# A change to a kernel

A Trainium2 kernel in raw Bass. Each change is traced through the code before it is run; then its result is given, and at the end why.

## The inputs

From the reference program:

~~~python
D_MODEL = 2048
BATCH = 1
SEQ = 256
DEPTH = 2
CHUNK = 64
N_MIXERS = 3
EPS = 1e-6
DA_HEAD_DIM = 128
DA_HEADS = D_MODEL // (2 * DA_HEAD_DIM)
DA_VALUE_DIM = 2 * DA_HEAD_DIM
Q_BLOCK = 128
S5_GROUP = 16
S5_GROUPS = D_MODEL // S5_GROUP
S5_STATE = 64
S5_DT_MIN = 0.001
S5_DT_MAX = 0.1
RET_QK_DIM = 256
RET_HEADS = D_MODEL // RET_QK_DIM
RET_V_DIM = 2 * RET_QK_DIM
ROPE_BASE = 10000.0
D_FF = 4 * D_MODEL
N_A = (DEPTH + N_MIXERS - 1) // N_MIXERS
N_B = (DEPTH + N_MIXERS - 2) // N_MIXERS
N_C = DEPTH // N_MIXERS
F32 = jnp.float32
DEPTH_2 = 1
FOX_HEAD_DIM = 128
FOX_WIDTH = D_MODEL // 2
FOX_HEADS = FOX_WIDTH // FOX_HEAD_DIM
RWKV_HEAD_DIM = 64
RWKV_WIDTH = D_MODEL // 2
RWKV_HEADS = RWKV_WIDTH // RWKV_HEAD_DIM
DECAY_LORA = max(32, int(round(D_MODEL ** 0.5 * 1.8 / 32)) * 32)
AAA_LORA = max(32, int(round(D_MODEL ** 0.5 * 1.8 / 32)) * 32)
RMS_EPS = 1e-6
GN_EPS = 64e-5
L2_EPS = 1e-12
FOX_COLS = sum(FOX_SIZES)
RWKV_COLS = sum(RWKV_SIZES)
def setup_inputs(seed=0):
    out = dict(first_inputs(seed))
    for name, value in second_inputs(seed + 1).items():
        if name != "x":
            out[name + "_2"] = value
    return out
def setup_inputs(seed=0):
    import zlib
    import numpy as np
    out = dict(_drawn_inputs(seed))
    spreads = {}
    factors = {'a_subln': 3.411,
     'b_a_re': 64.0,
     'b_a_im': 30.12,
     'b_log_dt': 36.576,
     'b_b_re': 41.192,
     'b_b_im': 44.288,
     'b_c_re': 42.984,
     'b_c_im': 45.912,
     'fox_forget_bias_2': 21.92,
     'rwkv_w2_2': 4.965,
     'rwkv_a0_2': 5.784,
     'rwkv_r_k_2': 3.746,
     'rwkv_ln_w_2': 4.389,
     'rwkv_ln_b_2': 8.0}
    for name, (base, spread) in spreads.items():
        noise = np.random.default_rng([zlib.crc32(name.encode()), seed]).standard_normal(out[name].shape)
        drawn = base * np.exp(spread * noise) if base else spread * noise
        out[name] = __import__('jax').numpy.asarray(drawn.astype(out[name].dtype))
    for name, factor in factors.items():
        out[name] = (out[name] * factor).astype(out[name].dtype)
    return out
~~~

## The kernel

This version passes the check below. Parts that the changes do not touch are left out, as marked.

~~~python
import math
from contextlib import ExitStack
import concourse.bass as bass
from concourse import mybir
F32 = mybir.dt.float32
F32R = mybir.dt.float32r
ALU = mybir.AluOpType
ACT = mybir.ActivationFunctionType
AX = mybir.AxisListType.X
P = 128
S = 256
MT = S // P
D = 2048
KT = D // P
NW = 512
UK = 2
UNITS = KT // UK
# ... lines 18 to 21 left out
SPLIT = 4
QT = D // NW
GROUPS = KT // 2
# ... lines 25 to 37 left out
R_HD = 64
R_HEADS = H1 // R_HD
# ... lines 40 to 45 left out
TC = 64
# ... lines 47 to 126 left out
def rwkv_steps():
# ... lines 128 to 141 left out
    for m in range(MT):
# ... lines 143 to 145 left out
        dve += [(name, m, k) for k in range(2) for name in ("gi", "x0", "xi")] + [("xt", m, k) for k in range(2)]
# ... lines 147 to 194 left out
def build(nc, I, out):
    with ExitStack() as ctx:
        def sb(name, shape, dt=F32):
            return ctx.enter_context(nc.sbuf_tensor(name, shape, dt))
        def sem(name):
            return ctx.enter_context(nc.semaphore(name))
        regions = {}
        def area(name, kib):
            base = (nc.sbuf_base + 31) // 32 * 32
            sb(name, [P, kib * 256])
            regions[name] = (base, kib * 1024)
        def at(region, offset_kib, name, shape, dt=F32):
            base, size = regions[region]
            nbytes = 4 * math.prod(shape[1:])
            assert offset_kib * 1024 + nbytes <= size, (name, offset_kib, nbytes, size)
            return nc.alloc_sbuf_tensor_at(name, shape, dt, offset=base + int(offset_kib * 1024))
        X = sb("X", [P, MT, D])
        raw = sb("raw", [P, RAW, UK, NW])
        wH = sb("wH", [P, SPLIT, UK, NW], F32R)
        wL = sb("wL", [P, SPLIT, UK, NW], F32R)
        area("stg", 8)
        area("low", 2)
        area("gain", 8)
        stg = at("stg", 0, "stgs", [P, 2, MT, NW])
        gain = at("gain", 0, "gains", [P, D])
        area("xt", 32)
        area("hid", 32)
# ... lines 222 to 227 stand in the diff
        gain2 = at("mix", 16, "gain2", [P, D])
        qT = at("hid", 0, "qT", [P, KT, S])
        kT = at("hid", 16, "kT", [P, KT, S])
        va = at("mix", 0, "va", [P, MT, D])
        oa = at("mix", 16, "oa", [P, MT, D])
        ms = at("mix", 32, "ms", [P, 2, 2, S])
        pd = at("mix", 36, "pd", [P, 2, S])
        pT = at("mix", 38, "pT", [P, 2, MT, P])
        osq = at("mix", 40, "osq", [P, DA_VD])
        subg = at("mix", 41, "subg", [P, DA_VD])
        lamv = at("mix", 42, "lamv", [P, 4, DA_HD])
        lamp = at("mix", 44, "lamp", [P, 2, DA_HD])
        sb_b = at("mix", 0, "sb_b", [P, 2, S5_P, S5_C])
        sb_bb = at("mix", 8, "sb_bb", [P, S5_C, 2, S5_P])
        sb_c = at("mix", 16, "sb_c", [P, 2, KT, 2, S5_P])
        sb_t = at("mix", 32, "sb_t", [P, S5_P, S5_C])
        sv = at("gain", 0, "sv", [P, 22, S5_P])
        pks = at("gain", 5.5, "pks", [P, 3, 2, S5_P])
        gA = at("mix", 0, "gA", [P, S5_C, 2, S5_P])
        sb_t2 = at("mix", 32, "sb_t2", [P, S5_C, S5_P])
        bT = at("mix", 16, "bT", [P, 2, KT, 2, S5_P])
        cT = at("mix", 36, "cT", [P, S5_PAIRS, 2, S5_C])
        bpad = at("mix", 0, "bpad", [P, S5_PAIRS, 2, 2, S5_C])
        FW = at("mix", 16, "FW", [P, S5_HP, 2, 5 * S5_C])
# ... lines 252 to 256 left out
        skT = at("gain", 5, "skT", [P, KT])
# ... lines 258 to 265 left out
        gt = at("xt", 0, "gt", [P, 3, 4, 2, S5_P])
        rt = at("xt", 6, "rt", [P, 4, 4, 2, S5_N])
        ft = at("xt", 14, "ft", [P, 3, 4, 2, S5_L * S5_C])
        ut = at("xt", 20, "ut", [P, 4, 4, S5_N])
        up = at("xt", 24, "up", [P, 2, 2 * P])
        dd = at("xt", 26, "dd", [P, 3, 4, S5_N])
# ... lines 272 to 274 left out
        zz = at("stg", 0, "zz", [P, 2, 2, 4, S5_N])
        xs = at("stg", 4, "xs", [P, 2, 2, 4, S5_N])
# ... lines 277 to 307 left out
        A4 = [at("xt", 8 + 16 * e, f"A4{e}", [P, 8, 4, TC]) for e in range(2)]
        XG = [at("stg", 4 * k, f"XG{k}", [P, 8, 2, TC]) for k in range(2)]
# ... lines 310 to 380 left out
        rs_by = small[:, 124:132].rearrange("p (m s) -> p m s", m=MT)
        rs4 = small[:, 132:136]
        ident = sb("ident", [P, P])
        dmask = sb("dmask", [P, P])
        acc = [[ctx.enter_context(nc.psum_tensor(f"acc{a}{m}", [P, NW], F32)) for m in range(MT)] for a in range(2)]
        tp = [ctx.enter_context(nc.psum_tensor(f"tp{b}", [P, 2, S], F32)) for b in range(2)]
        wk = [ctx.enter_context(nc.psum_tensor(f"wk{b}", [P, 2, S], F32)) for b in range(2)]
        raw_in = [sem(f"raw_in{j}") for j in range(RAW)]
        high_done = sem("high_done")
        split_done = sem("split_done")
        unit_used = sem("unit_used")
        acc_free = sem("acc_free")
        gain_first = [sem(f"gain_first{q}") for q in range(QT)]
        gain_spread = sem("gain_spread")
        ones_set = sem("ones_set")
        gain_in = sem("gain_in")
        x_in = [sem(f"x_in{q}") for q in range(QT)]
        ssum_done = sem("ssum_done")
        sumsq_done = sem("sumsq_done")
        std_done = sem("std_done")
        rstd_done = sem("rstd_done")
        scale_done = sem("scale_done")
        scale_own = sem("scale_own")
        x2_done = sem("x2_done")
        xn_done = sem("xn_done")
# ... lines 406 to 412 stand in the diff
        const_b = sem("const_b")
        mask_step = sem("mask_step")
        lam_in = sem("lam_in")
        lam_step = sem("lam_step")
        lam_exp = sem("lam_exp")
        d_pe, d_act, d_dve = sem("d_pe"), sem("d_act"), sem("d_dve")
        out_done = sem("out_done")
        s5_in = sem("s5_in")
        s5_act = sem("s5_act")
        s5_step = sem("s5_step")
        s5_pool = sem("s5_pool")
        s5_turn = sem("s5_turn")
        s5_back = sem("s5_back")
        s5_out = sem("s5_out")
        g_out = [sem(f"g_out{e}") for e in range(S5_L - 1)]
        s5_cin = sem("s5_cin")
        s5_bin = sem("s5_bin")
        powers_out = sem("powers_out")
        kernels_out = sem("kernels_out")
        phases_out = [sem("phases_out0"), sem("phases_out1")]
        powr_out = sem("powr_out")
        powr_in = sem("powr_in")
        rs_made = sem("rs_made")
        rs_summed = sem("rs_summed")
        rs_in = sem("rs_in")
# ... lines 438 to 466 left out
        block = ctx.enter_context(nc.Block())
        @block.sync
        def _(sp):
            t = Tally()
            def load(c, j, src, wide=False):
                sp.wait_ge(split_done, c * UNITS + (j + 1))
                dst = raw[:, j % RAW]
                if wide:
# ... lines 475 to 483 left out
            def stream_mlp(w1, w2):
# ... lines 485 to 487 left out
                with sp.Fori(0, FB) as b:
                    for c in range(4):
                        for j in range(UNITS):
                            load(b * 8 + (c0 + c), j, w1v[j % HALF][:, :, bass.ds(b * D + (2 * c + j // HALF) * S, S)], wide=True)
# ... lines 492 to 591 left out
        @block.gpsimd
        def _(pool):
# ... lines 594 to 657 left out
            def s5_tables():
# ... lines 659 to 676 left out
                wide = [P, S5_C // 4, S5_P]
                ar, ai = sv[:, 19].unsqueeze(1).broadcast_to(wide), sv[:, 12].unsqueeze(1).broadcast_to(wide)
# ... lines 679 to 800 left out
            def previous_tokens():
                for n in range(8):
                    par = 1 - n % 2
                    pool.wait_ge(acc_free, 2 * (SECOND_FILL + 8 + n) + 6)
                    pool.wait_ge(shift_out, 2 * n + 1)
                    pool.dma_start(prev[1:P], stg[0:P - 1, par]).then_inc(prev_in, 16)
                    pool.dma_start(prev[0:1, 1], stg[P - 1:P, par, 0]).then_inc(prev_in, 16)
# ... lines 808 to 849 left out
        @block.tensor
        def _(pe):
            t = Tally()
            def product(c, fill, par, aH, aL, mid=None, first=None, n=NW, between=None, slots=SLOTS):
                pe.wait_ge(acc_free, fill * 2 + 2)
                for j in range(UNITS):
                    if j == HALF and mid is not None:
                        mid()
                    if first is not None:
                        first(j)
                    if between is not None and j in slots:
                        between(slots.index(j))
                    pe.wait_ge(high_done, c * UNITS + (j + 1))
                    for u in range(UK):
                        k = j * UK + u
                        for m in range(MT):
                            rows, bank = slice(m * P, m * P + P), acc[par][m][:, 0:n]
                            nc.tensor.matmul(bank, aH[:, k, rows], wH[:, j % SPLIT, u, 0:n], start=k == 0, stop=False)
                            nc.tensor.matmul(bank, aL[:, k, rows], wH[:, j % SPLIT, u, 0:n], start=False, stop=False)
                    pe.wait_ge(split_done, c * UNITS + (j + 1 + RAW))
                    for u in range(UK):
                        k = j * UK + u
                        for m in range(MT):
                            rows, bank = slice(m * P, m * P + P), acc[par][m][:, 0:n]
                            last = nc.tensor.matmul(bank, aH[:, k, rows], wL[:, j % SPLIT, u, 0:n],
                                                    start=False, stop=k == KT - 1)
# ... lines 876 to 882 stand in the diff
                        wide = [w[:, j % SPLIT].rearrange("p u (a n) -> p (u a) n", a=2) for w in (wH, wL)]
                        if lead and j == 0:
                            pe.wait_ge(group_free, t.lead + 8)
                        if lead and j == 3:
                            pe.wait_ge(group_free, t.lead + 10)
                        pe.wait_ge(high_done, c * UNITS + (j + 1))
# ... lines 889 to 904 stand in the diff
                pe.wait_ge(group_free, n + 1)
                for src, dst in blocks:
                    last = nc.tensor.transpose(dst, src, ident[:])
                last.then_inc(group_done, 1)
            def turn_wide(src, ready=None):
                for g in range(GROUPS):
                    if ready:
                        ready(g)
                    n = t.group + g
                    turn(n, [(src[:, m, (2 * g + k) * P:(2 * g + k + 1) * P], tp[g % 2][:, k, m * P:m * P + P])
                             for k in range(2) for m in range(MT)])
                t.group += GROUPS
            def ready(n0):
                return lambda j: pe.wait_ge(group_free, n0 + j + 3)
            def turn_stg(n, par):
                for g in range(2):
                    turn(n + g, [(stg[:, par, m, (2 * g + k) * P:(2 * g + k + 1) * P],
                                  tp[g][:, k, m * P:m * P + P]) for k in range(2) for m in range(MT)])
            def norm_turn():
                n0 = t.group
                turn_wide(xn, lambda g: pe.wait_ge(xn_done, MT * (QT * t.norm + g // 2 + 1)))
                t.norm += 1
                return ready(n0)
            def lead_turn(q):
                pe.wait_ge(xn_done, MT * (QT * (t.norm - 1) + q + 1))
# ... lines 930 to 945 left out
            def mlp(after=None, tail=False):
                c0, f0, q0 = t.chunk, t.fill, t.square
                def block_of(b, lead=False, after=None, tail=False):
                    for c in range(4):
                        hidden(b * 8 + (c0 + c), b * 12 + (f0 + 2 * c), lead=lead and c == 0)
                        if after:
                            after(c)
                    for c in range(4):
                        product(b * 8 + (c0 + 4 + c), b * 12 + (f0 + 8 + c), c % 2, hH, hL,
                                mid=lead_mid(c - 1) if c and tail else None,
                                first=(lambda j: pe.wait_ge(hid_low, b * 8 + (q0 + j + 1))) if c == 0 else None)
# ... lines 957 to 971 left out
            def warm(n):
                for _ in range(n):
                    nc.tensor.matmul(acc[1][0][:, 0:P], ones[:], ones[:], start=True, stop=True)
# ... lines 975 to 989 left out
            c0, f0, g0 = t.chunk, t.fill, t.group
            def qk_turns(w, kind):
                c = 3 * w + kind
                pe.wait_ge(acc_free, 2 * (f0 + c) + 6)
# ... lines 994 to 1013 left out
            def sums(i):
                h, qt = i // 2, i % 2
                pe.wait_ge(acc_free, 4 + 2 * (f0 + 3 * (h // 2) + 3))
# ... lines 1017 to 1047 left out
            for c in range(12):
                product(c0 + c, f0 + c, c % 2, xH, xL, first=first_input if c == 0 else None,
# ... lines 1050 to 1059 left out
            product(c0 + 12, f0 + 12, 0, hH, hL, first=last_heads)
# ... lines 1061 to 1064 left out
            for c in range(13, 16):
                product(c0 + c, f0 + c, c % 2, hH, hL, mid=lead_mid(c - 13))
# ... lines 1067 to 1102 left out
            def awake(n):
                for _ in range(n):
                    nc.tensor.matmul(acc[0][0][:, 0:P], ones[:], ones[:], start=True, stop=True)
            t.norm += 1
            pe.wait_ge(acc_free, 2 * t.fill + 2)
            awake(15)
            pe.wait_ge(acc_free, 2 * t.fill + 4)
# ... lines 1110 to 1119 left out
            def inputs_of(b):
# ... lines 1121 to 1123 left out
                for h in range(2):
                    if h:
                        pe.wait_ge(s_pe, SPE["u0", b])
                    for e in range(2):
                        x = 2 * h + e
                        last = nc.tensor.transpose(acc[1][0][:, x * S5_N:(x + 1) * S5_N], up[quad[h], b % 2, e * P:(e + 1) * P],
# ... lines 1130 to 1143 left out
            def outputs_of(b):
# ... lines 1145 to 1148 left out
                for e in range(2):
                    for h in range(2):
                        x = 2 * h + e
                        for g in range(2):
                            o = acc[0][g][quad[h], e * 64:(e + 1) * 64]
# ... lines 1154 to 1157 left out
            def mixed_turn(j):
                pe.wait_ge(s_act, SACT["e", 2 * j + 1, 1])
                pe.wait_ge(group_free, n0 + j + 2)
                bank = acc[1][1][:].rearrange("p (a s) -> p a s", a=2)
# ... lines 1162 to 1169 left out
            def first_unit(j):
# ... lines 1171 to 1181 left out
                for u in range(UK):
                    k = GLU_FIRST[j] * UK + u
                    for m in range(MT):
                        rows = slice(m * P, m * P + P)
                        last = nc.tensor.matmul(banks[m], hH[:, k, rows], wL[:, j % SPLIT, u], start=False, stop=k == KT - 1)
# ... lines 1187 to 1212 left out
            c0, f0, g0 = t.chunk, t.fill, t.group
            def stg_turn(c):
                def mid():
                    pe.wait_ge(acc_free, 2 * (f0 + c) + 6)
# ... lines 1217 to 1247 left out
            for c in range(9):
                if c == 6:
                    pe.wait_ge(f_act, FACT["lo", 1])
                product(c0 + c, f0 + c - (c > 5), c % 2, xH, xL, mid=mid_of(c), first=lead_first if c == 0 else None,
# ... lines 1252 to 1287 left out
            for k in range(8):
                product(t.chunk + k, t.fill + k, (k + 1) % 2, xH, xL, between=lambda i: slot(3 * k + i))
# ... lines 1290 to 1294 left out
            B = [acc[0][0], acc[0][1], acc[1][0], acc[1][1]]
# ... lines 1296 to 1352 left out
            for k in range(8):
                product(t.chunk + k, t.fill + k, (k + 1) % 2, xH, xL, between=lambda i: prep_slot(3 * k + i))
# ... lines 1355 to 1364 left out
            pe.wait_ge(acc_free, 2 * t.fill + 4)
            half = [slice(0, TC), slice(TC, P)]
# ... lines 1367 to 1370 left out
            place = lambda p, c, lv: half[1 - c] if p % 2 and lv in (2, 4) else half[c]
            for m in range(MT):
                for j in range(4):
# ... lines 1374 to 1382 left out
                    for pp in range(2):
                        for v in range(2):
                            for e, c in quads:
                                p = 2 * j + pp
                                o = B[b0 + e][half[c], (2 * pp + v) * P:(2 * pp + v + 1) * P]
                                last = nc.tensor.matmul(o, bkT[m][half[e], p, v, half[c]], kkrT[m][half[e], p, :, half[c]],
# ... lines 1389 to 1391 left out
                for p in range(R_PAIRS):
                    for e, c in quads:
                        last = nc.tensor.matmul(B[2 * e][half[c], p * TC:(p + 1) * TC], kkrT[m][half[e], p, 0, half[c]],
                                                bkT[m][half[e], p, 0, half[c]], start=True, stop=True)
                RPE.mark(r_pe, last, "L", m)
                wait(name_dve=("A", m, 3, 1))
                for h in range(R_HEADS):
                    for c in range(2):
                        last = nc.tensor.matmul(B[6 + h // 8][half[c], (h % 8) * TC:(h % 8 + 1) * TC], A4[h // 8][half[c], h % 8, 2],
                                                vr[half[c], m, head(h)], start=True, stop=True)
# ... lines 1402 to 1429 left out
                for name, b0 in (("U", 0), ("W", 2)):
                    for h in heads:
                        for c in range(2):
                            src = kkh[m][half[c], head(h)] if name == "U" else AV[half[c], h]
                            last = nc.tensor.matmul(B[b0 + nat(h) // 8][half[c], (nat(h) % 8) * TC:(nat(h) % 8 + 1) * TC],
                                                    XG[h // 8][half[c], h % 8, 0], src, start=True, stop=True)
                    RPE.mark(r_pe, last, name, m)
                wait(("U", m, 1))
                for p in range(R_PAIRS):
                    for c, e in quads:
                        cols = slice(p * P + 64 * e, p * P + 64 * e + 64)
                        last = nc.tensor.matmul(B[c][half[e], p * TC:(p + 1) * TC], nU[m][half[c], cols], bt[m][half[c], cols],
                                                start=True, stop=True)
                RPE.mark(r_pe, last, "M", m)
                for p in range(R_PAIRS):
                    for c, e in quads:
                        cols = slice(p * P + 64 * e, p * P + 64 * e + 64)
                        last = nc.tensor.matmul(B[4 + c][half[e], p * TC:(p + 1) * TC], nU[m][half[c], cols], A4[e][half[c], p, 1],
# ... lines 1448 to 1450 left out
                for p in range(R_PAIRS):
                    for c, e in quads:
                        cols = slice(p * P + 64 * e, p * P + 64 * e + 64)
                        nc.tensor.matmul(B[2 + c][half[e], p * TC:(p + 1) * TC], kr[half[c], m, cols], vr[half[c], m, cols],
                                         start=True, stop=False)
                    for c, e in quads:
                        cols = slice(p * P + 64 * e, p * P + 64 * e + 64)
                        last = nc.tensor.matmul(B[2 + c][half[e], p * TC:(p + 1) * TC], bt[m][half[c], cols], nW[half[c], cols],
                                                start=False, stop=True)
                RPE.mark(r_pe, last, "N", m)
                for h in heads:
                    cols = slice((nat(h) % 8) * TC, (nat(h) % 8 + 1) * TC)
                    for c in range(2):
                        nc.tensor.matmul(B[6 + nat(h) // 8][half[c], cols], A4[h // 8][half[c], h % 8, 1], nW[half[c], head(h)],
                                         start=True, stop=False)
                    for c in range(2):
                        last = nc.tensor.matmul(B[6 + nat(h) // 8][half[c], cols], A4[h // 8][half[c], h % 8, 3], vr[half[c], m, head(h)],
                                                start=False, stop=True)
                RPE.mark(r_pe, last, "Y", m)
                for c in range(2):
# ... lines 1471 to 1476 left out
                    for p in range(R_PAIRS):
                        for e in range(2):
                            last = nc.tensor.matmul(B[c][half[e], p * TC:(p + 1) * TC], MM[half[e], c, p], ST[half[e], c, p],
# ... lines 1480 to 1482 left out
                    for p in range(R_PAIRS):
                        for e in range(2):
                            last = nc.tensor.matmul(B[4 + e][half[c], p * TC:(p + 1) * TC], kkrT[m][half[e], p, 1, half[c]], ST[half[e], c, p],
# ... lines 1486 to 1490 left out
            c0, f0, g0 = t.chunk, t.fill, t.group + 4
# ... lines 1492 to 1494 left out
            for c in range(4):
                for j in range(UNITS):
                    par = j // HALF
                    if j % HALF == 0:
                        pe.wait_ge(acc_free, (f0 + 2 * c + par) * 2 + 2)
# ... lines 1500 to 1509 left out
                    for u in range(UK):
                        k = j * UK + u
                        for m in range(MT):
                            rows, bank = slice(m * P, m * P + P), acc[par][m][:]
                            nc.tensor.matmul(bank, xH[:, k, rows], wH[:, j % SPLIT, u], start=k % 8 == 0, stop=False)
                            nc.tensor.matmul(bank, xL[:, k, rows], wH[:, j % SPLIT, u], start=False, stop=False)
                    pe.wait_ge(split_done, (c0 + c) * UNITS + (j + 1 + RAW))
                    for u in range(UK):
                        k = j * UK + u
                        for m in range(MT):
                            rows, bank = slice(m * P, m * P + P), acc[par][m][:]
                            last = nc.tensor.matmul(bank, xH[:, k, rows], wL[:, j % SPLIT, u], start=False, stop=k % 8 == 7)
# ... lines 1522 to 1532 left out
            def last_high(j, m):
                for u in range(UK):
                    k, rows = j * UK + u, slice(m * P, m * P + P)
                    nc.tensor.matmul(acc[1][m][:], hH[:, k, rows], wH[:, j % SPLIT, u], start=k == 0, stop=False)
                    nc.tensor.matmul(acc[1][m][:], hL[:, k, rows], wH[:, j % SPLIT, u], start=False, stop=False)
            def last_low(j, m):
                for u in range(UK):
                    k, rows = j * UK + u, slice(m * P, m * P + P)
                    last = nc.tensor.matmul(acc[1][m][:], hH[:, k, rows], wL[:, j % SPLIT, u], start=False, stop=k == KT - 1)
                return last
            c = t.chunk + 3
            pe.wait_ge(acc_free, (t.fill + 3) * 2 + 2)
# ... lines 1545 to 1559 left out
        @block.scalar
        def _(act):
            t = Tally()
            def split(c, half, small=False, units=None):
                for j in units or range(half * HALF, half * HALF + HALF):
# ... lines 1565 to 1568 left out
                    nc.scalar.copy(wH[:, j % SPLIT, :, 0:n], raw[:, j % RAW, :, 0:n]).then_inc(high_done, 1)
# ... lines 1570 to 1613 left out
            def high(n, nh, bank, dst):
                act.wait_ge(group_done, n + 1)
                nc.scalar.copy(dst, tp[bank][:]).then_inc(group_high, 1)
# ... lines 1617 to 1633 left out
            def added(q):
                act.wait_ge(acc_free, t.x_ready - MT * (QT - 1 - q))
            def lead_begins():
                t.lead = t.group
                t.group += GROUPS
                t.norm += 1
            def lead_high(q):
                for g in (2 * q, 2 * q + 1):
                    high(t.lead + g, None, g % 2, xH[:, 2 * g:2 * g + 2])
            def lead_square(q, count=1):
                if q == QT - 1:
                    nc.scalar.activation(small[:, 103 + t.norm:104 + t.norm], eps, ACT.Sqrt)
                if q:
                    act.wait_ge(sumsq_done, MT * (QT * (t.norm - 1) + q))
                for m in range(MT):
                    nc.scalar.activation(wk[m][:].rearrange("p a s -> p (a s)"), X[:, m, q * NW:(q + 1) * NW], ACT.Square,
                                         accum_out=ssq[:, m, q:q + 1]).then_inc(sumsq_done, 1)
            def lead_root():
                act.wait_ge(ssum_done, t.norm)
                nc.scalar.activation(std, ss, ACT.Sqrt, bias=eps, scale=1.0 / D).then_inc(std_done, 1)
            def lead_ends(ready, n=2):
                split(t.chunk, 1, units=range(4, 4 + n))
                lead_high(3)
                split(t.chunk, 1, units=range(4 + n, 8))
                ready(3)
                lead_square(3)
                lead_root()
            def mlp(after=None, ready=added, tail=False):
                lead_ends(ready, 1)
# ... lines 1663 to 1683 stand in the diff
                            lead_high(c - 5)
                        last = after and b == FB - 1 and c == 7
# ... lines 1686 to 1692 stand in the diff
                if after:
                    for b in range(1, FB):
                        block_of(b, after=lambda c: after(8 * b + c))
                else:
                    with act.Fori(1, FB - 1 if tail else FB) as b:
                        block_of(b)
                t.chunk += 8 * FB
                t.fill += 12 * FB
                t.square += 8 * FB
                t.x_ready = 4 + 2 * t.fill
                if tail:
                    lead_begins()
                    block_of(FB - 1, tail=True)
            act.dma_start(gain[0:1, 0:NW], I["norm_mix"][0:1, 0:NW]).then_inc(gain_first[0], 16)
            act.wait_ge(const_b, 3)
            act.dma_start(lamv[:], I["a_lambda"].rearrange("o a d -> o (a d)").broadcast_to([P, 4 * DA_HD])).then_inc(lam_in, 16)
            act.dma_start(subg[:], I["a_subln"].broadcast_to([P, DA_VD])).then_inc(lam_in, 16)
            lead_begins()
            lead_high(0)
            split(0, 0, units=(0,))
            for q in range(1, QT):
                split(0, 0, units=(q,))
                lead_high(q)
            g0 = t.group
# ... lines 1717 to 1726 left out
            def qk_turned(w, kind):
                for g in range(2):
# ... lines 1729 to 1731 left out
                    nc.scalar.copy(dst[:, k:k + 2], tp[g][:]).then_inc(group_free, 1)
            def qkv_out(c):
# ... lines 1734 to 1737 left out
                for m in range(MT):
                    dst = stg[:, c % 2, m]
# ... lines 1740 to 1743 left out
                    nc.scalar.activation(dst, acc[c % 2][m][:], ACT.Copy, scale=rstd[:, m:m + 1]).then_inc(acc_free, 1)
# ... lines 1745 to 1751 left out
            def turned_probs(i):
# ... lines 1753 to 1756 left out
                nc.scalar.copy(pT[:, i % 2].rearrange("p k q -> p (k q)")[:, 0:nk], tp[i % 2][:, 0, 0:nk]).then_inc(group_free, 1)
            def outs(i):
# ... lines 1759 to 1761 left out
                DACT.mark(d_act, nc.scalar.copy(o, tp[i % 2][:, 1]), "out", i)
# ... lines 1763 to 1823 left out
            def s5_square(q, f):
                act.wait_ge(acc_free, 2 * (f + q) + 6)
# ... lines 1826 to 1837 left out
            nc.scalar.copy(rs4, tp[0][:, 0, 0:S5_L]).then_inc(rs_in, 1)
# ... lines 1839 to 1852 left out
            def turned_inputs(b):
# ... lines 1854 to 1856 left out
                SACT.mark(s_act, nc.scalar.copy(ut[:, b % 4].rearrange("p x n -> p (x n)"), acc[1][0][:, 0:4 * S5_N]), "t", b)
# ... lines 1858 to 1868 left out
            def gelus(b):
# ... lines 1870 to 1877 left out
                for g in range(2):
                    y = acc[0][g][:, 0:P].rearrange("p (e s c) -> p s e c", e=2, s=S5_L)
                    SACT.mark(s_act, nc.scalar.activation(o[:, :, :, g], y, ACT.Gelu_apprx_tanh), "e", b, g)
            permuted(0)
            for k in range(S5_B + 5):
# ... lines 1883 to 1893 left out
                if k >= 6 and k % 2 == 0:
                    j = (k - 6) // 2
                    act.wait_ge(group_done, n0 + j + 1)
                    nc.scalar.copy(hH[:, j:j + 9:8].rearrange("p k (n s) -> p k s n", s=S5_L),
                                   acc[1][1][:].rearrange("p (k s n) -> p k s n", k=2, s=S5_L)).then_inc(group_high, 1)
# ... lines 1899 to 1902 left out
            c0, f0 = t.chunk, t.fill
# ... lines 1904 to 1910 left out
            def gate(c):
# ... lines 1912 to 1916 left out
                for m in range(MT):
                    bank = acc[0][m][:] if c else tp[m][:].rearrange("p a s -> p (a s)")
                    nc.scalar.activation(stg[:, (c // 2) % 2, m], bank, ACT.Sigmoid).then_inc(acc_free, 1)
# ... lines 1920 to 1933 left out
            c0, f0, g0 = t.chunk, t.fill, t.group
# ... lines 1935 to 1944 left out
            def small_out():
                act.wait_ge(f_pe, FPE["lT",])
                FACT.mark(f_act, nc.scalar.copy(lT[0:LORA], tp[0][0:LORA]), "lT")
                FACT.mark(f_act, nc.scalar.activation(nct[0:F_HEADS], tp[1][0:F_HEADS, 0], ACT.Copy, scale=-1.0 / F_SCALE), "nc")
            def second_turned(c):
                if c < 4:
                    for g in range(2):
# ... lines 1952 to 1954 left out
                        nc.scalar.copy(dst[:, k:k + 2], tp[g][:]).then_inc(group_free, 1)
# ... lines 1956 to 1959 left out
            def second_out(c):
# ... lines 1961 to 1963 left out
                for m in range(MT):
                    r = rboth[:, m:m + 1]
                    src = acc[c % 2][m][:]
                    if c < 4 or 9 <= c < 17:
                        dst = stg[:, c % 2, m]
                    elif 5 <= c < 9:
                        dst = (fv if c < 7 else fz)[:, m, ((c - 1) % 2) * NW:((c - 1) % 2 + 1) * NW]
                    elif c > 16:
                        dst = stg[:, c % 2, m]
# ... lines 1973 to 1981 left out
                    elif c > 16:
                        nc.scalar.activation(dst, src, ACT.Sigmoid, scale=r).then_inc(acc_free, 1)
                    else:
                        nc.scalar.activation(dst, src, ACT.Copy, scale=r).then_inc(acc_free, 1)
                if c > 16:
                    n = c - 17
                    act.wait_ge(acc_free, 2 * (f0 + 16 + n) + 6)
                    act.dma_start(gates[n // 4][:, :, (n % 4) * NW:(n % 4 + 1) * NW], stg[:, c % 2]).then_inc(gate_out[c % 2], 16)
# ... lines 1990 to 1997 left out
            def fox_turned(i):
                nk = (i % 2 + 1) * P
                act.wait_ge(f_pe, FPE["ft", i])
                FACT.mark(f_act, nc.scalar.copy(fpT[:, i % 2].rearrange("p k q -> p (k q)")[:, 0:nk], tp[i % 2][:, 0, 0:nk]), "ft", i)
            def fox_out(i):
                h, qt = i // 2, i % 2
                act.wait_ge(f_pe, FPE["fv", i])
                FACT.mark(f_act, nc.scalar.copy(fo[:, qt, h * F_HD:(h + 1) * F_HD], tp[i % 2][:, 1, 0:F_HD]), "fv", i)
# ... lines 2006 to 2022 left out
            B = [acc[0][0], acc[0][1], acc[1][0], acc[1][1]]
# ... lines 2024 to 2028 left out
            def prep_slot(p):
                if p == 2:
                    RACT.mark(r_act, nc.scalar.copy(decayR[:], decay[:]), "decay")
# ... lines 2032 to 2038 left out
                if s == 1:
# ... lines 2040 to 2047 left out
                    RACT.mark(r_act, nc.scalar.copy(sgH[m][:], sg[m][:]), "sgH", m)
# ... lines 2049 to 2060 left out
                if s in (7, 9):
                    if s == 7:
                        act.wait_ge(r_dve, RDVE["bt", m])
                    for i in range(2 * s - 14, 2 * s - 10):
                        dst = (bkT if i < 4 else kkrT)[m][:, 4 * (i % 2):4 * (i % 2) + 4, (i // 2) % 2]
                        act.wait_ge(r_pe, RPE["T", m, i])
                        RACT.mark(r_act, nc.scalar.copy(dst, C[i % 4].rearrange("p (a t) -> p a t", a=4)), "T", m, i)
            slot_chunks(prep_slot, lambda k: second_out(17 + k))
            t.fill += 24
            def high_half(k0):
                for g in range(4):
                    high(t.group + g, None, g % 2, xH[:, k0 + 2 * g:k0 + 2 * g + 2])
# ... lines 2073 to 2077 left out
            for m in range(MT):
                act.wait_ge(r_pe, RPE["AV", m])
                for e in range(2):
                    RACT.mark(r_act, nc.scalar.copy(AV[:, 8 * e:8 * e + 8].rearrange("p a s -> p (a s)"), B[6 + e]), "AV", m, e)
                for lv in range(1, LEVELS + 2):
                    for k in range(2):
                        act.wait_ge(r_pe, RPE["H", m, lv, k])
                        for i in range(2):
                            x, b = XG[k].rearrange("p (a i) v t -> p a i v t", i=2)[:, :, i], B[4 + 2 * k + i]
                            if 1 < lv < LEVELS:
                                h = nc.scalar.copy(x.rearrange("p a v t -> p a (v t)"), b.rearrange("p (a w) -> p a w", a=4))
                            else:
                                h = nc.scalar.copy(x[:, :, 1 if lv == 1 else 0], b[:, 0:4 * TC].rearrange("p (a t) -> p a t", a=4))
# ... lines 2091 to 2098 left out
                for c in range(2):
                    RACT.mark(r_act, nc.scalar.copy(MM[:, c].rearrange("p a s -> p (a s)"), B[c]), "M", m, c)
                act.wait_ge(r_pe, RPE["Y", m])
                for q in range(2):
                    RACT.mark(r_act, nc.scalar.copy(yy[m][:, q * NW:(q + 1) * NW], B[6 + q]), "Y", m, q)
# ... lines 2104 to 2140 left out
            for m in range(MT):
                act.wait_ge(acc_free, t.x_ready - 1 + m)
# ... lines 2143 to 2151 left out
        @block.vector
        def _(dve):
            t = Tally()
            def split(c, half, small=False, units=None):
                for j in units or range(half * HALF, half * HALF + HALF):
# ... lines 2157 to 2208 left out
            def low_of(g):
                low(t.high + g, g % 2, xH[:, 2 * g:2 * g + 2], xL[:, 2 * g:2 * g + 2])
# ... lines 2211 to 2220 left out
            def lead_gain(q, g=gain, fill=None, glu=None):
                cols = slice(q * NW, (q + 1) * NW)
                for m in range(MT):
                    if fill is not None:
                        dve.wait_ge(acc_free, 2 * fill + 5 + m)
# ... lines 2226 to 2228 left out
            def lead_low(q):
                for g in (2 * q, 2 * q + 1):
                    low(t.lead_high + g, g % 2, xH[:, 2 * g:2 * g + 2], xL[:, 2 * g:2 * g + 2])
# ... lines 2232 to 2242 left out
            def add_scaled(c, par, cols):
                done(c)
                for m in range(MT):
                    x = X[:, m, cols]
                    nc.vector.scalar_tensor_tensor(x, acc[par][m][:], rstd_sq[:, m:m + 1], x, ALU.mult, ALU.add).then_inc(acc_free, 1)
# ... lines 2248 to 2250 left out
                dve.wait_ge(std_done, t.norm + 1)
                nc.vector.reciprocal(rstd, std).then_inc(rstd_done, 1)
                dve.wait_ge(rstd_done, t.norm + 1)
                dve.wait_ge(gain_in, 32)
                for q in order:
                    cols = slice(q * NW, (q + 1) * NW)
                    for m in range(MT):
                        nc.vector.scalar_tensor_tensor(xn[:, m, cols], X[:, m, cols], rstd[:, m:m + 1], gain[:, cols],
                                                       ALU.mult, ALU.mult).then_inc(xn_done, 1)
                t.norm += 1
            def add_to_x(c, par, cols):
                done(c)
                for m in range(MT):
                    nc.vector.tensor_tensor(X[:, m, cols], X[:, m, cols], acc[par][m][:], ALU.add).then_inc(acc_free, 1)
            def mlp(after=None, tail=None):
                lead_ends(1)
                nc.vector.tensor_tensor(rstd_sq, rstd, rstd, ALU.mult).then_inc(scale_own, 1)
                t.scale += 1
                dve.wait_ge(scale_own, t.scale)
                c0, f0, q0 = t.chunk, t.fill, t.square
                def block_of(b, after=None, entry=False, tail=None):
                    def low_of(h):
                        dve.wait_ge(hid_high, b * 8 + (q0 + h + 1))
                        nc.vector.tensor_tensor(hL[:, 2 * h:2 * h + 2], stg[:, h % 2, :, 0:S],
# ... lines 2275 to 2283 stand in the diff
                        if 1 <= c <= 4:
                            low_of(2 * c - 1)
                        if c < 4:
                            squared(2 * c)
                        if tail and c >= 5:
                            lead_low(c - 5)
                        last = after and b == FB - 1 and c == 7
                        split(b * 8 + (c0 + c + 1), 0, units=(0, 1, 2) if last else None)
                        if c < 4:
                            low_of(2 * c)
                            squared(2 * c + 1)
                        else:
                            add_scaled(b * 8 + (c0 + c), c % 2, slice((c - 4) * NW, (c - 3) * NW))
                            if tail:
                                if c == 4:
                                    tail()
                                lead_gain(c - 4, gain2, fill=b * 12 + (f0 + 4 + c))
                        if after:
                            after(c)
                block_of(0, after, entry=True)
                if after:
                    for b in range(1, FB):
                        block_of(b, after=lambda c: after(8 * b + c))
                else:
# ... lines 2308 to 2316 left out
            nc.vector.sem_inc(acc_free, 4)
# ... lines 2318 to 2450 left out
            def factors():
# ... lines 2452 to 2462 left out
                for o, op, p0, q0 in ((15, ALU.add, (11, 0), (12, 1)), (16, ALU.subtract, (12, 0), (11, 1))):
                    link(nc.vector.tensor_tensor(sv[:, 17], sv[:, p0[0]], sv[:, p0[1]], ALU.mult))
                    link(nc.vector.tensor_tensor(sv[:, 18], sv[:, q0[0]], sv[:, q0[1]], ALU.mult))
# ... lines 2466 to 2476 left out
            def input_matrices(n):
                wide = [P, S5_P, S5_C]
                cr, ci = sv[:, 15].unsqueeze(2).broadcast_to(wide), sv[:, 16].unsqueeze(2).broadcast_to(wide)
# ... lines 2480 to 2488 left out
            def phases():
                dve.wait_ge(s5_turn, 1)
                for g in range(2):
                    half = slice(64 * g, 64 * g + 64)
                    src = wk[0][half].rearrange("p a s -> p (a s)")[:, 0:3 * P].rearrange("p (v s g) -> p v s g", v=3, g=2)
                    nc.vector.tensor_copy(srs[half], src[:, :, :, g]).then_inc(s5_back, 1)
            def turned_matrices(b, dst, sign):
                for g in range(2):
                    half = slice(64 * g, 64 * g + 64)
                    src = wk[b % 2][half].rearrange("p a s -> p (a s)").rearrange("p (s g c) -> p s g c", g=2, c=S5_C)
                    nc.vector.tensor_scalar(dst(half, (b % 4) * 16, b // 4, g), src[:, :, g], sign if b >= 4 else 1.0,
                                            None, ALU.mult).then_inc(s5_back, 1)
            def output_matrices(b):
                dve.wait_ge(s5_turn, b + 2)
                turned_matrices(b, lambda half, s0, r, g: cT[half, s0:s0 + 16, r], -1.0)
            def input_matrices_turned(b):
                dve.wait_ge(s5_pool, S5_HIGH if b < 4 else S5_CLEAR)
                dve.wait_ge(s5_turn, b + 10)
                turned_matrices(half_order[b], lambda half, s0, r, g: bpad[half, s0:s0 + 16, r, g], 1.0)
# ... lines 2508 to 2581 left out
            wide = [P, MT, S5_L]
            nc.vector.tensor_tensor(rs_by, rstd.unsqueeze(2).broadcast_to(wide), every4.unsqueeze(1).broadcast_to(wide),
# ... lines 2584 to 2622 left out
            for k in range(S5_B + 5):
# ... lines 2624 to 2628 left out
                if k >= 6 and k % 2 == 0:
# ... lines 2630 to 2632 left out
                    nc.vector.tensor_tensor(tokens(hL), acc[1][1][:].rearrange("p (k s n) -> p k s n", k=2, s=S5_L),
# ... lines 2634 to 2640 left out
            c0, f0 = t.chunk, t.fill
# ... lines 2642 to 2644 left out
            def glu(c):
# ... lines 2646 to 2648 left out
                for m in range(MT):
                    g = stg[:, (c // 2) % 2, m]
                    cols = slice((c // 2) * NW, (c // 2 + 1) * NW)
                    dve.wait_ge(acc_free, 2 * (f0 + c - 1) + 6 + m)
                    nc.vector.tensor_tensor(g, g, acc[1][m][:], ALU.mult).then_inc(acc_free, 1)
                    dve.wait_ge(acc_free, 2 * (f0 + c) + 4 + m + 1)
# ... lines 2655 to 2677 left out
            c0, f0 = t.chunk, t.fill
# ... lines 2679 to 2705 left out
            def shift_mix(n):
# ... lines 2707 to 2713 left out
                nc.vector.tensor_tensor(o, prev[:], stg[:, c % 2], ALU.subtract).then_inc(shift_mul, 1)
# ... lines 2715 to 2719 left out
                nc.vector.tensor_tensor(o, o, stg[:, c % 2], ALU.add).then_inc(shift_out, 2)
# ... lines 2721 to 2770 left out
            B = [acc[0][0], acc[0][1], acc[1][0], acc[1][1]]
            B = [b[:] for b in B] + C
            hd = lambda t: t.rearrange("p (h n) -> p h n", n=R_HD)
            wide = lambda t: t.unsqueeze(2).broadcast_to([P, R_HEADS, R_HD])
# ... lines 2775 to 2791 left out
            def keys_scaled(m):
# ... lines 2793 to 2798 left out
                step(TT(hd(kk[:]), hd(kk[:]), wide(rsm[:, 2]), ALU.mult), "kk", m)
# ... lines 2800 to 2858 left out
            def low_half(k0, parts=range(4)):
                for g in parts:
                    low(t.high + g, g % 2, xH[:, k0 + 2 * g:k0 + 2 * g + 2], xL[:, k0 + 2 * g:k0 + 2 * g + 2])
# ... lines 2862 to 2869 left out
            def end_centre(m):
                y = yy[m]
                own("nm", m)
                step(TT(hd(y[:]), hd(y[:]), wide(rsm[:, 3]), ALU.add), "yc", m)
# ... lines 2874 to 2880 left out
            def end_gated(m):
                y = yy[m]
                own("vs", m)
                step(TT(hd(y2[:]), hd(vr[:, m]), wide(rsm[:, 8 + m]), ALU.mult), "bv", m)
# ... lines 2885 to 2887 left out
                step(TT(hd(y[:]), hd(y[:]), wide(rsm[:, 7]), ALU.mult), "yn", m)
# ... lines 2889 to 2897 left out
            def gate_ahead():
                step(TT(hd(y2[:]), hd(vr[:, 1]), wide(rsm[:, 9]), ALU.mult), "bv", 1)
# ... lines 2900 to 2904 left out
            def end_last():
# ... lines 2906 to 2909 left out
                step(TT(hd(y[:]), hd(y[:]), wide(rsm[:, 7]), ALU.mult), "yn", 1)
# ... lines 2911 to 2915 left out
            for m in range(MT):
# ... lines 2917 to 2938 left out
                for k in range(2):
                    own("gi", m, k)
                    step(TT(XG[k][:, :, 0], A4[k][:, :, 0], over(level[:, 1, 0:TC]), ALU.mult), "xt", m, k)
# ... lines 2942 to 2989 left out
            c0, f0, h0 = t.chunk, t.fill, t.high
# ... lines 2991 to 2994 left out
            def gated(c, g):
                dve.wait_ge(unit_used, (c0 + c) * UNITS + ((g + 1) * HALF + SPLIT))
                dve.wait_ge(gates_in[c % 2], 32 * (c // 2 + 1))
                for m in range(MT):
                    v = gg[:, c % 2, g, m]
                    TT(v, v, acc[g][m][:], ALU.mult).then_inc(acc_free, 1)
            def mixed(c):
# ... lines 3002 to 3004 left out
                dve.wait_ge(acc_free, 2 * (f0 + 2 * c) + 8)
                for m in range(MT):
                    TT(stg[:, c % 2, m], gg[:, c % 2, 0, m], gg[:, c % 2, 1, m], ALU.add).then_inc(mix_done, 1)
# ... lines 3008 to 3029 left out
            for m in range(MT):
                dve.wait_ge(last_done, m + 1)
                nc.vector.tensor_tensor(X[:, m, cols], X[:, m, cols], acc[1][m][:], ALU.add).then_inc(acc_free, 1)
                dve.wait_ge(acc_free, 2 * (t.fill + 3) + 5 + m)
# ... lines 3034 to 3063 left out
~~~

## The check

Each version is built for the chip and then run in the instruction-level simulator with its race detector on. The run must end, and the outputs must be finite and agree with the reference within bounds. A version can fail by a data race, a semaphore race, a deadlock, NaN or inf, wrong values, a read of memory that it has not written, or a refusal by the build. The simulator fills memory that was never written with NaN and refuses most reads of bytes that still belong to an earlier tile.

## Change 1, to the kernel above

~~~diff
--- before.py
+++ after.py
@@ -222,6 +222,7 @@
         area("mix", 48)
         xH = at("xt", 0, "xH", [P, KT, S], F32R)
         xL = at("xt", 16, "xL", [P, KT, S], F32R)
+        xHL = at("xt", 0, "xHL", [P, 2, KT, S], F32R)
         hH = at("hid", 0, "hH", [P, KT, S], F32R)
         hL = at("hid", 16, "hL", [P, KT, S], F32R)
         xn = at("mix", 0, "xn", [P, MT, D])
@@ -406,7 +407,8 @@
         group_done = sem("group_done")
         group_high = sem("group_high")
         group_free = sem("group_free")
-        relu_done = sem("relu_done")
+        low_term = sem("low_term")
+        square_done = sem("square_done")
         hid_high = sem("hid_high")
         hid_low = sem("hid_low")
         const_a = sem("const_a")
@@ -876,7 +878,6 @@
                     last.then_inc(unit_used, 1)
             def hidden(c, fill, lead=False):
                 for half in range(2):
-                    tile = [acc[half][m][:, 0:S] for m in range(MT)]
                     pe.wait_ge(acc_free, (fill + half) * 2 + 2)
                     for i in range(HALF):
                         j = half * HALF + i
@@ -889,16 +890,15 @@
                         for u in range(2 * UK):
                             k = 2 * UK * i + u
                             for m in range(MT):
-                                block = wide[0][:, u, m * P:(m + 1) * P]
-                                nc.tensor.matmul(tile[m], block, xH[:, k], start=k == 0, stop=False)
-                                nc.tensor.matmul(tile[m], block, xL[:, k], start=False, stop=False)
+                                nc.tensor.matmul(acc[half][m][:], wide[0][:, u, m * P:(m + 1) * P], xHL[:, :, k],
+                                                 start=k == 0, stop=False)
                         if lead and j == 1:
                             lead_turn(3)
                         pe.wait_ge(split_done, c * UNITS + (j + 1 + RAW))
                         for u in range(2 * UK):
                             k = 2 * UK * i + u
                             for m in range(MT):
-                                last = nc.tensor.matmul(tile[m], wide[1][:, u, m * P:(m + 1) * P], xH[:, k],
+                                last = nc.tensor.matmul(acc[half][m][:, 0:S], wide[1][:, u, m * P:(m + 1) * P], xH[:, k],
                                                         start=False, stop=k == KT - 1)
                         last.then_inc(unit_used, 1)
             def turn(n, blocks):
@@ -1663,21 +1663,21 @@
                 c0, f0, q0 = t.chunk, t.fill, t.square
                 def block_of(b, after=None, entry=False, tail=False):
                     def high_of(h):
-                        act.wait_ge(acc_free, b * 24 + (2 * (f0 + h) + 6))
+                        act.wait_ge(square_done, b * 8 + (q0 + h + 1))
                         nc.scalar.copy(hH[:, 2 * h:2 * h + 2], stg[:, h % 2, :, 0:S]).then_inc(hid_high, 1)
-                    def rectified(h):
+                    def low_terms(h):
                         act.wait_ge(unit_used, (b * 8 + (c0 + h // 2)) * UNITS + (h % 2 * HALF + HALF + SPLIT))
                         if h >= 2:
                             act.wait_ge(hid_low, b * 8 + (q0 + h - 1))
                         for m in range(MT):
-                            nc.scalar.activation(stg[:, h % 2, m, 0:S], acc[h % 2][m][:, 0:S], ACT.Relu).then_inc(relu_done, 1)
+                            nc.scalar.copy(stg[:, h % 2, m, 0:S], acc[h % 2][m][:, S:2 * S]).then_inc(low_term, 1)
                     for c in range(8):
                         if c or not entry:
                             split(b * 8 + (c0 + c), 1)
                         if 1 <= c <= 4:
                             high_of(2 * c - 1)
                         if c < 4:
-                            rectified(2 * c)
+                            low_terms(2 * c)
                         if tail and c >= 5:
                             added(c - 5)
                             lead_square(c - 5)
@@ -1686,7 +1686,7 @@
                         split(b * 8 + (c0 + c + 1), 0, units=(0, 1, 2) if last else None)
                         if c < 4:
                             high_of(2 * c)
-                            rectified(2 * c + 1)
+                            low_terms(2 * c + 1)
                         if after:
                             after(c)
                 block_of(0, after, entry=True)
@@ -2275,9 +2275,12 @@
                                                 hH[:, 2 * h:2 * h + 2].bitcast(F32), ALU.subtract).then_inc(hid_low, 1)
                     def squared(h):
                         for m in range(MT):
-                            dve.wait_ge(relu_done, b * 16 + (2 * (q0 + h) + m + 1))
+                            dve.wait_ge(low_term, b * 16 + (2 * (q0 + h) + m + 1))
                             r = stg[:, h % 2, m, 0:S]
-                            nc.vector.tensor_tensor(r, r, acc[h % 2][m][:, 0:S], ALU.mult).then_inc(acc_free, 1)
+                            nc.vector.tensor_tensor(r, r, acc[h % 2][m][:, 0:S], ALU.add).then_inc(acc_free, 1)
+                        dve.wait_ge(acc_free, b * 24 + (2 * (f0 + h) + 6))
+                        r = stg[:, h % 2, :, 0:S]
+                        nc.vector.scalar_tensor_tensor(r, r, 0.0, r, ALU.max, ALU.mult).then_inc(square_done, 1)
                     for c in range(8):
                         if c or not entry:
                             split(b * 8 + (c0 + c), 1)
~~~

### Trace

**Step 1. Hunks.**
- SBUF names: `xHL` is added at region `xt` offset 0, shape `[P, 2, KT, S]`, F32R, over `xH` and `xL`.
- Semaphores: `relu_done` goes; `low_term` and `square_done` come.
- PE `hidden`: the `tile` list goes. Two wH matmuls into columns 0:S become one into the whole bank `acc[half][m]`, with moving operand `xHL[:, :, k]`. The wL matmul still goes to columns 0:S.
- ACT `block_of`: `high_of` waits on `square_done`. `rectified` becomes `low_terms`, a copy of columns S:2S to `stg`, counted in `low_term`.
- DVE `squared`: waits on `low_term`, adds columns 0:S, counts `acc_free`, waits for it, then one `scalar_tensor_tensor` over both m, counted in `square_done`.

**Step 2. Does `xHL` cover the right bytes?** The size is 4·2·16·256 = 32768 bytes, exactly the 32 KiB of `area("xt", 32)`, so the assert in `at` holds. Index 0 starts at 0 and index 1 at 16·256·4 = 16384 bytes, where `xL` is placed. So `xHL[:, 0, k]` is `xH[:, k]` and `xHL[:, 1, k]` is `xL[:, k]`. No SBUF is added. The writers use the names `xH` and `xL`, both F32R; the bytes are identical.

**Step 3. Is the operand legal?** The moving AP is [128, 2, 256] with steps 4096 and 1, which gives 512 columns, the stated moving maximum. The step fits 16 bits. The output is `acc[half][m][:]`, 512 fp32, one 2 KiB bank. A 3-D moving operand against a 2-D output appears in the A products: `kkrT[m][half[e], p, :, half[c]]` into a [64, 128] slice, so the builder accepts that form. The stationary block is 128 columns as before.

**Step 4. Accumulation by hand.** For half 0, i=0, u=0, k=0: start clears the bank's bits and writes all 512 columns. For k=1..3 both column halves add. Then the wL matmuls for k=0..3 add into 0:S with start False. At i=3, u=3, k=15 ends. Columns 0:S hold wH·xH + wL·xH; columns S:2S hold wH·xL. Their sum is the old value apart from rounding order. The PSUM page of the Trainium skill says the first matmul clears the bits of the whole bank. Only one start falls in each bank per fill, at k=0, so no partial sum is lost.

**Step 5. Is the missing stop on S:2S a fault?** `stop=k == KT - 1` now reaches only columns 0:S. The same page says the last flag has no observable effect and that a synchronised mid-group read is allowed. On the chip this is harmless. Whether the simulator insists on a stop for each column is not stated; this leaves some doubt.

**Step 6. Are both halves of `xHL` ready at the first read?** In the lead case j=0 waits `group_free` for `t.lead + 8`, and j=3 for `t.lead + 10`. `ready` uses n0+j+3 for group j, so 8 means groups 0..5 (k up to 11) and 10 means group 7. Units j=0..2 read k=0..11 and j=3 reads k=12..15. The old code read `xL` right behind `xH` under the same waits, so the merged read is no earlier in what it needs. Its exact pattern at k=0 touches neither `xH[:, 12:]` nor other tiles. Only a detector that takes bounding ranges would object, while `lead_high(3)` is writing.

**Step 7. ACT side.** `low_terms(h)` waits `unit_used` for the half's last unit. That increment sits on the final wL matmul, and matmuls complete in order, so S:2S is complete. For h=0 it writes `stg[:, 0]`; for h=2 it waits `hid_low` q0+1, which is `low_of(0)`; for h=7 it waits q0+6, `low_of(5)`. `low_of(h-2)` itself waited `hid_high`, so the ACT read of that slot is over too. At block b+1, h=0: the PE product at c=4 waited `hid_low` up to q0+8 before the next `hidden`, and `unit_used` follows it. The slot is free.

**Step 8. DVE counts.** `low_term` rises two per h; the wait is b·16 + 2(q0+h) + m + 1. For b=0, h=0 this gives 2q0+1 and 2q0+2; for h=7, 2q0+15 and 2q0+16; for b=1, h=0, 2q0+17. Correct while `t.square` advances 8 per block, as `t.square += 8 * FB` shows for ACT. `square_done` rises once per h against b·8 + q0+h+1, the counting that `hid_high` uses.
The initial `sem_inc(acc_free, 4)` plus two per fill gives 2(f+1)+4 = 2f+6 once fill f is free. The new wait b·24 + 2(f0+h)+6 is therefore met exactly by both adds of this h. The final read of `stg` has its same-engine wait, which the VectorE page requires.

**Step 9. PSUM banks.** Can ACT and DVE meet in one bank? ACT reads `acc[h%2][0]`, signals, and then reads `acc[h%2][1]`, while DVE reads bank m=0. DVE waits for its own m, so each bank is handed over. The next h uses the other pair. PE refills only after `acc_free`, which follows the DVE read, which follows the ACT read. No pair is left unordered.

**Step 10. Arithmetic.** The call order matches `scalar_tensor_tensor(x, acc, rstd_sq, x, mult, add)`: (r max 0)·r, which is relu(r)². A negative r gives −0, harmless. Both inputs and the output are one identical AP `[P, MT, S]`, written in place, element by element, in the same start quadrant. The add has one PSUM input only.

**Step 11. Deadlock?** DVE at c: `squared(2c)`, split, `low_of(2c)`, `squared(2c+1)`. ACT: `low_terms(2c)`, split, `high_of(2c)`, `low_terms(2c+1)`. `high_of(2c)` needs `squared(2c)`, issued before DVE's split; `low_of(2c)` needs `high_of(2c)`. At c=1, `high_of(1)` needs `squared(1)` from c=0, and `low_terms(3)` needs `low_of(1)`, which follows the first split in DVE's c=1. Every wait points backwards.

**Step 12. Leftovers.** No printed line still names `relu_done` or `tile`. One more semaphore is used; the total cannot be formed. The `after` callbacks on PE are left out, so whether one touches columns S:2S during c<4 is not visible.

**Step 13. Weighing.** No fault follows from the printed lines. The riskiest new access is ACT's read of `acc[h % 2][m][:, S:2 * S]`; the `unit_used` wait orders it behind PE, and DVE's `low_term` wait holds off the bank's reuse. The residual risk is a stop or aliasing check in the builder or simulator. The forecast is a pass.

Verdict before the run: it passes the check (chance of passing: 85 in 100).

### Result

The version read memory that it had not written, or went out of bounds.

~~~text
RuntimeError: Attempt to read data for sbuf tensor xHL_53 (id: 20) accessed memory that's potentially conflicting with
  - xH_51 (line 210, 
~~~

## Trying a fix

The message refuses a read of `xHL_53`, id 20, because its bytes conflict with `xH_51`. Line 210 belongs to `xH_51` and is the allocating return in `at`; the text is cut there. The change's added `xHL` line makes a separate tensor over the 32768 bytes of `xH` and `xL`. `lead_high` writes through `xH`, and the low parts go through `xL`; no printed line writes `xHL`. The merged matmul in `hidden` then reads `xHL[:, :, k]`, whose bytes belong to other tensors. Step 2 took equal bytes as enough. The repair must give writers and readers one owner. Allocating `xHL` once and taking `xH` and `xL` as its views does this for every use, left-out lines included, and keeps the merged matmul. No other added name has the slip.

~~~diff
--- before.py
+++ after.py
@@ -221,7 +221,7 @@
         area("hid", 32)
         area("mix", 48)
-        xH = at("xt", 0, "xH", [P, KT, S], F32R)
-        xL = at("xt", 16, "xL", [P, KT, S], F32R)
         xHL = at("xt", 0, "xHL", [P, 2, KT, S], F32R)
+        xH = xHL[:, 0]
+        xL = xHL[:, 1]
         hH = at("hid", 0, "hH", [P, KT, S], F32R)
         hL = at("hid", 16, "hL", [P, KT, S], F32R)
~~~

Every write through `xH` or `xL` now belongs to `xHL`, so the merged read finds its own bytes. Offsets, counts and the space total stay the same. Slicing such a view already happens with `wide[0]` and the entries of `B`. Remaining risks are a left-out line that needs a tensor handle, a race check over the strided read's bounding range, and the missing stop on columns S:2S, which the first fault may have hidden. A pass is likelier than not. Chance of passing: 77 in 100.

The patched version passed the check.

The run confirms that views of one `xHL` let the merged read through, and that the bounding-range and missing-stop risks in the forecast drew no refusal. It was not run on a chip. The patch only quiets the check: offsets, waits and instructions stay the same. It adds no order, gives up no part of the change, and leaves no other place to mend in the printed lines.

## Why change 1 failed

The deciding rule is the check's own, not the hardware's: most reads of bytes that still belong to an earlier tile are refused, the read of this matmul's moving operand among them. Before the change, `xH` and `xL` were written and read under their own names. The patch moves no byte and mends no chip fault. The printed `group_free` waits cover the copies, so a chip would likely compute the same values either way.

The trace in hindsight. Step 2 closed on "the bytes are identical". Steps 1 and 2 and the printed lines already held the facts needed: three separate `at(...)` allocations, writes under two of the names and a read under the third. Applying the check's rule to them gives the refusal before any run. Other overlays such as `gt` at `xt` 0 do not support a cross-name read, since they are separate tensors with separate contents.

Step 6 looked for an objection only in bounding ranges, the wrong property. Step 13 mentioned an "aliasing check" as residual risk but never followed it up. Its claim that no fault follows from the printed lines was false, and it named ACT's read of columns S:2S as the riskiest new access when the refused one was the read through `xHL`. Step 5's doubt about the missing stop on columns S:2S has no bearing on this failure: the patched version keeps those flags and passed the check. The other counts, 32768 bytes and the waits of 8 and 10, hold on recount.

To carry over. To carry over, when a change adds a new allocation over the bytes of existing tensors to read them together, check that the writers use that same allocation or views of it; under this checker most reads, through one allocation, of bytes written through another are refused, even where the addresses match.
